# Two layers of softmax attention and gated linear attention with block products

A Trainium2 kernel in Tile, and a series of changes to it. Each change is traced through the code, then its result is given.

The kernel runs two layers over 512 tokens of width 2048, each with softmax attention heads, a gated linear attention path and an output projection. Weights stream in as `Job` objects whose `load`, `high` and `low` steps split each chunk into two F32R parts. `std_gemm` multiplies directly, and `fast_gemm` forms seven block products P1 to P7 and hands combined blocks to a consumer. Attention heads, the forget gate and the operand sums are Python generators in `tasks`, with short postponed steps in `delayed`; `pump` mixes them between the weight products. Tiles come from tagged pools with fixed slot counts, and the dependences recorded on tiles, with a few `tc.issue_after` edges, order the engines.

## The inputs

The reference program's inputs, by name, type and shape:

~~~text
x: float32 [1, 512, 2048]
w_in: float32 [2, 2048, 7184]
w_out: float32 [2, 2048, 2048]
g_pre: float32 [2, 2048]
g_post: float32 [2, 2048]
w_alpha: float32 [2, 16, 512]
b_alpha: float32 [2, 512]
g_gla: float32 [2, 1024]
g_att: float32 [2, 1024]
rel_bias: float32 [2, 8, 257]
~~~

## The kernel

This version passes the check below. Parts that the changes do not touch are left out, as marked.

~~~python
from contextlib import ExitStack, nullcontext
import concourse.bass as bass
import concourse.tile as tile
from concourse import mybir
from concourse._compat import with_exitstack
F32 = mybir.dt.float32
F32R = mybir.dt.float32r
BF16 = mybir.dt.bfloat16
AF = mybir.ActivationFunctionType
ALU = mybir.AluOpType
PSUM = bass.MemoryType.PSUM
DRAM = bass.MemoryType.DRAM
P = 128
L = 2
S = 512
D = 2048
W = 512
NT = S // P
KT = D // P
NCH = KT // 2
NB_IN = 14
NB = NB_IN + D // W
EPS = 1e-6
QS = 128 ** -0.5
NEG = -3.0e38
MASKED = -1.0e30
# ... lines 27 to 41 left out
):
    nc = tc.nc
    cpool = ctx.enter_context(tc.tile_pool(name="cpool", bufs=1))
    slots = ctx.enter_context(tc.tile_pool(name="slots", bufs=1))
    ring = ctx.enter_context(tc.tile_pool(name="ring", bufs=4))
    tmp = ctx.enter_context(tc.tile_pool(name="tmp", bufs=8))
    small = ctx.enter_context(tc.tile_pool(name="small", bufs=6))
    ps_mm = ctx.enter_context(tc.tile_pool(name="ps_mm", bufs=4, space=PSUM))
    ps_ax = ctx.enter_context(tc.tile_pool(name="ps_ax", bufs=4, space=PSUM))
    dpool = ctx.enter_context(tc.tile_pool(name="dpool", bufs=1, space=DRAM))
    def act_table(name):
        tc.keep_in_program_order(nc.scalar.preload_act_table_set(name))
    act_table("silu_and_others")
    serial = [0]
    def nm(s):
        serial[0] += 1
        return f"{s}_{serial[0]}"
    def slot(tag, shape, dtype=F32):
        return slots.tile([P] + shape, dtype, tag=tag, name=nm(tag))
    def rtile(tag, shape=(2, W), dtype=F32, bufs=4):
        return ring.tile([P] + list(shape), dtype, tag=tag, name=nm(tag), bufs=bufs)
    def t2(shape=(512,), dtype=F32):
        return tmp.tile([P] + list(shape), dtype, tag="t2", name=nm("t2"))
    def ev():
        return tmp.tile([P, 512], F32, tag="ev", name=nm("ev"), bufs=6)
    def sgt(shape):
        return tmp.tile([P] + shape, F32, tag="sg", name=nm("sg"), bufs=2)
    def sm(cols, tag="sm", bufs=None):
        return small.tile([P, cols], F32, tag=tag, name=nm(tag), **({"bufs": bufs} if bufs else {}))
    def aux():
        return ps_ax.tile([P, 512], F32, tag="ax", name=nm("ax"))
    def dram(shape, name):
        return dpool.tile(shape, F32, tag=name, name=name)
# ... lines 75 to 83 left out
    def flat(t):
        return t.bitcast(F32).rearrange("p a b -> p (a b)")
    def split(hi, lo, src):
        nc.scalar.copy(hi, src)
        nc.vector.tensor_tensor(out=lo, in0=src, in1=hi.bitcast(F32), op=ALU.subtract)
    def split_scaled(hi, lo, src, scale):
        nc.scalar.activation(hi, src, AF.Copy, scale=scale)
        nc.vector.scalar_tensor_tensor(
            out=lo, in0=src, scalar=scale, in1=hi.bitcast(F32), op0=ALU.mult, op1=ALU.subtract
        )
    gcol = cpool.tile([P, L * 2 * KT], F32, tag="gcol", name="gcol")
    cst = cpool.tile([P, 3 * P + 2], F32, tag="cst", name="cst")
    ident = cst[:, 0:P]
    chunk_ind = cst[:, 2 * P : 2 * P + 2]
    ones = cst[:, 2 * P + 2 : 3 * P + 2]
    mhalf = cpool.tile([P, 4], F32, tag="mhalf", name="mhalf")
    eps = cpool.tile([P, 1], F32, tag="eps", name="eps")
    later = cpool.tile([P, P], F32R, tag="later", name="later")
    CO = (0, 4, 1, 5, 2, 6, 3, 7)
    OO = (5, 4, 7, 6, 2, 3, 0, 1)
    PAIRS = ((GG0, GG1), (AV0, AV1), (QK01, QK23), (QK45, QK67), (GK, GQ), (GV0, GV1))
    W23 = (NB_IN + 2, NB_IN + 3)
    C_IN, C_END = (0, 1, 2, 3), (2, 3, 0, 1)
    MIDDLE = (("P6", 0), ("P3", 0), ("P6", 1), ("P3", 1), ("P6", 2), ("P6", 3), ("P3", 2), ("P3", 3))
    def products(cs, *names):
        return [(p, c) for p in names for c in cs]
    def middle(cs):
        return [(p, cs[i]) for p, i in MIDDLE]
    PROD = products(C_IN, "P1", "P5") + middle(C_IN) + products(C_IN, "P7", "P2", "P4")
    PROD_END = products(C_END, "P1", "P2", "P5")
    PROD_END += middle(C_END) + products(C_END, "P7", "P4")
    LEFT = {"P5": "S1", "P6": "S2", "P3": "S4", "P7": "S3", "P4": "A22"}
    last_evac = [None]
    last_cast, last_load, last_low, last_norm, last_state = [None], [None], [None], [None], [None]
# ... lines 118 to 120 left out
    class Job:
        def __init__(self, l, kind, c, b0, b1=None, pair=None):
            self.l, self.kind, self.c, self.b0, self.b1, self.pair = l, kind, c, b0, b1, pair
            self.a = None
        def fetch(self, tile_, blk, c):
            last_load[0] = nc.sync.dma_start(tile_, w[self.l, blk, c].rearrange("p (k n) -> p k n", k=2)).ins
            return tile_
        def load(self):
            k, c, p, b0, b1 = self.kind, self.c, self.pair, self.b0, self.b1
            end = b0 == W23[0]
            top, bottom = (c + 4, c) if end else (c, c + 4)
            if k == "std":
                i = done["load"]
                if i == 0:
# ... lines 135 to 153 left out
            elif k == "P5":
                p["r", c] = self.fetch(rtile("raw"), b1, top)
            elif k == "P6":
                p["r", c] = self.fetch(rtile("raw"), b1, bottom)
            elif k == "P7":
                p["r", c] = self.fetch(rtile("raw"), b0, top)
            elif k == "P2" or k == "P4" and end:
                p["r", c] = self.fetch(rtile("raw"), b0, bottom)
            src = (so_d if end else sa_d)[self.l].get((LEFT.get(k), c))
            if src is not None:
                until(lambda: (self.l, end, LEFT[k], c) in made)
                self.a = rtile("sa", (2, 512), F32R)
                nc.sync.dma_start(flat(self.a), src)
        def high(self):
            k, c, p = self.kind, self.c, self.pair
            if k == "std":
                src = self.raw
            else:
                h, r = p["H", c], p.get(("r", c))
                src = h if k in ("P1", "P5", "P6", "P4") else r
                if k in ("P5", "P6") or k == "P4" and self.b0 == W23[0]:
                    nc.vector.tensor_tensor(out=h, in0=h, in1=r, op=ALU.add)
                elif k == "P7":
                    with tc.issue_after(lows[-2]):
                        nc.vector.tensor_tensor(out=r, in0=h, in1=r, op=ALU.subtract)
            self.src = src
            self.wh = rtile("wh", dtype=F32R)
            if done["high"] == 0:
                nc.vector.tensor_copy(self.wh[:, 0, :], src[:, 0, :])
                last_cast[0] = nc.scalar.copy(self.wh[:, 1, :], src[:, 1, :]).ins
                return
            with tc.issue_after(last_evac[0]) if last_evac[0] else nullcontext():
                last_cast[0] = nc.scalar.copy(self.wh, src).ins
        def low(self):
            self.wl = rtile("wl", dtype=F32R, bufs=3)
            for kk in range(2) if done["low"] == 0 else (slice(0, 2),):
                last_low[0] = nc.vector.tensor_tensor(
                    out=self.wl[:, kk, :], in0=self.src[:, kk, :], in1=self.wh[:, kk, :].bitcast(F32), op=ALU.subtract
                ).ins
            lows.append(last_low[0])
            if self.kind == "P2" and self.b0 != W23[0]:
                h = self.pair["H", self.c]
                nc.vector.tensor_tensor(out=h, in0=h, in1=self.src, op=ALU.add)
    stream = []
    for l in range(L):
        for _ in range(min(l, 1) + 1):
            stream += [Job(l, "std", c, AG0) for c in CO]
        stream += [Job(l, "std", c, AG1) for c in CO]
        for b0, b1 in PAIRS:
            pr = {}
            stream += [Job(l, k, c, b0, b1, pr) for k, c in PROD]
        for b in (NB_IN, NB_IN + 1):
            stream += [Job(l, "std", c, b) for c in OO]
        pr = {}
        stream += [Job(l, k, c, *W23, pr) for k, c in PROD_END]
        stream += [Job(l, "std", c, NB_IN + 1) for c in OO]
    done = {"load": 0, "high": 0, "low": 0}
    cursor = [0]
    def prepare(what, n):
        while done[what] < min(n, len(stream)):
            getattr(stream[done[what]], what)()
            done[what] += 1
    def take(l, blk, kind, c):
        i = cursor[0]
        job = stream[i]
        assert (job.l, job.b0, job.kind, job.c) == (l, blk, kind, c)
        for what in ("load", "high", "low"):
            prepare(what, i + 1)
        cursor[0] += 1
        return job
    def ahead():
        i = cursor[0]
        for what, n in (("load", 3), ("high", 3), ("low", 3), ("load", 4), ("high", 4), ("load", 5)):
            if what != "load" and all(z.kind == "std" for z in stream[i + n - 2 : i + n]):
                n -= 1
            prepare(what, i + n)
# ... lines 230 to 245 left out
    def until(cond):
        while not cond():
            assert tasks or delayed
            pump(1)
    def drain():
        while tasks or delayed:
            pump(1)
    def beside(main, other, every):
        n = 0
        while True:
            try:
                next(main)
            except StopIteration:
                break
            n += 1
            if n % every == 0:
                next(other, None)
            yield
        yield from other
    class Pace:
        def __init__(self, rate, skip=0):
            self.rate, self.due, self.skip = rate, 0.0, skip
        def __call__(self):
            if self.skip > 0:
                self.skip -= 1
                return
            self.due += self.rate
            pump(int(self.due))
            self.due -= int(self.due)
    def std_gemm(l, blk, outs, chunks, operand, evac, rate=0.0, skip=0, lag=0, strict=False):
        pss = {o: ps_mm.tile([P, W], F32, tag="mm", name=nm("mm")) for o in outs}
# ... lines 277 to 306 left out
    A = {}
    roles = ["XY", "YX"]
    def fast_gemm(l, pair, consume, rate=0.0, skip=0, feature_major=False, after=None, end=False, scaled=True):
        b0 = pair[0]
        acc = {n: [ps_mm.tile([P, W], F32, tag="mm", name=nm("mm")) for _ in range(2)] for n in roles[0]}
# ... lines 312 to 321 left out
        def copies(name, src):
            keep[name] = []
            for t in range(2):
                e = ev()
                if scaled:
                    nc.scalar.activation(e, src[t], AF.Copy, scale=inv_rms(l, 2 * (name == "p5") + t))
                else:
                    nc.scalar.copy(e, src[t])
                keep[name].append(e)
        def combine(ps, h, t, kept, sign, op):
            def f(dst):
                if scaled:
                    r = (inv_rms if sign > 0 else neg_inv_rms)(l, 2 * h + t)
                    nc.vector.scalar_tensor_tensor(out=dst, in0=ps, scalar=r, in1=kept, op0=ALU.mult, op1=op)
                elif sign > 0:
                    nc.vector.tensor_tensor(out=dst, in0=ps, in1=kept, op=op)
                else:
                    nc.vector.tensor_tensor(out=dst, in0=kept, in1=ps, op=ALU.subtract)
            return f
        def finished(k, t):
            x_, y_ = acc["X"][t], acc["Y"][t]
            if k == "P3":
                consume(1, 0, t, None, combine(y_, 0, t, keep["x"][t], 1, ALU.subtract))
            elif k == "P7":
                consume(1, 1, t, None, combine(x_, 1, t, keep["p5"][t], -1, ALU.add))
            elif k == "P2":
                consume(0, 0, t, None, combine(acc[target[k]][t], 0, t, keep["p1"][t], 1, ALU.add))
            elif k == "P4" and end:
                consume(0, 1, t, None, combine(y_, 1, t, keep["x"][t], 1, ALU.add))
            elif k == "P4":
                consume(0, 1, t, x_, None)
# ... lines 353 to 381 left out
        for k, c in prod:
# ... lines 383 to 401 left out
            pace()
    def settled(src, comb):
        if comb is None:
            return src
        z = t2()
        comb(z)
        return z
    def rsqrt(out_r, v):
        return nc.gpsimd.tensor_tensor(out=out_r, in0=v, in1=mhalf[:, : v.shape[-1]], op=ALU.pow).ins
    def rms_scale(out_r, ms):
        v = sm(ms.shape[-1])
        nc.scalar.activation(v, ms, AF.Identity, bias=eps)
        return rsqrt(out_r, v)
    def square_sum(out_ss, pieces):
        n = len(pieces)
        ss = sm(5)
        nc.gpsimd.memset(ss[:, n : n + 1], EPS)
        for i, a in enumerate(pieces):
            j = t2((a.shape[-1],), BF16)
            nc.scalar.activation(j, a, AF.Square, scale=D ** -0.5, accum_out=ss[:, i : i + 1])
        nc.vector.tensor_reduce(out=out_ss, in_=ss[:, : n + 1], axis=mybir.AxisListType.X, op=ALU.add)
    A21 = ("g8", "g11", "g0", "g1")
    KEEP = ("g14", "g15", "g2", "g3")
    STAGE = ("g16", "g17", "g4", "g5")
    XS0 = (("g6", "g7"), ("g12", "g13"))
    XS1 = ("g9", "g10")
    def load_row(half, j, src, q):
# ... lines 429 to 433 left out
        else:
            row = [tmp.tile([P, 512], F32, tag=tag, name=nm(tag), bufs=2) for tag in ("bias", "bias", "sg", "sg")]
# ... lines 436 to 440 left out
    def load_tokens(half, src, q):
        return [load_row(half, j, src, q) for j in range(2)]
    def piece(row, c0, n):
        wd = row[0].shape[-1]
        return row[c0 // wd][:, c0 % wd : c0 % wd + n]
    full = {}
    columns = set()
    def full_tile(half, c):
        return rtile("H") if half == 0 else slot(KEEP[c], [2, 512])
    def load_columns(i, half):
        kh, c = divmod(CO[i], 4)
        if kh == 0:
            full[half, c] = full_tile(half, c)
        with tc.issue_after(last_load[0]) if last_load[0] else nullcontext():
            last_load[0] = nc.sync.dma_start(full[half, c][:, kh, :], xt[half, CO[i]]).ins
        columns.add(i)
    norm = [small.tile([P, 3, NT], F32, tag="norm", name=nm("norm"), bufs=2) for _ in range(L)]
    normed = set()
    def inv_rms(l, t):
        return norm[l][:, 0, t : t + 1]
    def neg_inv_rms(l, t):
        return norm[l][:, 1, t : t + 1]
    def rms(l, t):
        return norm[l][:, 2, t : t + 1]
    def token_norms(l, half, xs):
# ... lines 466 to 480 left out
        yield
    def norm_row(l, halves, n):
        z = t2((256 * len(halves),))
        for i, half in enumerate(halves):
            nc.sync.dma_start(
                z[0:n, i * 256 : (i + 1) * 256], r_d[l][half].rearrange("a b -> (a b)").partition_broadcast(n)
            )
        return z
# ... lines 489 to 526 left out
    def prep_half(l, half, xs):
        for ch in CO:
            yield from prep_chunk(l, half, ch, xs)
        yield from token_norms(l, half, xs)
    def prep_first():
        for i, ch in enumerate(CO):
            while i not in columns:
                yield
            for half in range(2):
                yield from prep_chunk(0, half, ch, None)
        for half in range(2):
            while (half, 1) not in rows:
                yield
            yield from token_norms(0, half, [rows[half, j] for j in range(2)])
    def make_sums(l, end, tags, parts, chunks=range(4)):
        stage = [0]
        dst = (so_d if end else sa_d)[l]
        def add(out, in0, in1, op):
            with tc.issue_after(last_state[0]) if end else nullcontext():
                nc.vector.tensor_tensor(out=out, in0=in0, in1=in1, op=op)
        def put(name, c, src):
            op = slot(tags[stage[0] % 4], [2, 512], F32R)
            stage[0] += 1
            with tc.issue_after(last_cast[0]):
                split(op[:, 0, :], op[:, 1, :], src)
            nc.gpsimd.dma_start(dst[name, c], flat(op))
            made.add((l, end, name, c))
        for c in chunks:
            a11, a12, a21, a22 = parts(c)
            yield
            add(a22, a21, a22, ALU.subtract)
            put("S1", c, a22)
            yield
            add(a21, a11, a21, ALU.subtract)
            put("S3", c, a21)
            yield
            add(a22, a22, a11, ALU.subtract)
            put("S2", c, a22)
            yield
            add(a12, a12, a22, ALU.add)
            put("S4", c, a12)
            yield
    def token_sums(l):
        return make_sums(l, False, STAGE, lambda c: (full[0, c][:, 0, :], full[0, c][:, 1, :], full[1, c][:, 0, :], full[1, c][:, 1, :]))
    def output_sums(l, chunks):
        def parts(c):
            tiles = [t2() for _ in range(4)]
            for half in range(2):
                nc.sync.dma_start(
                    tiles[2 * half].rearrange("p (k n) -> p k n", k=2),
                    of_att[l][c][:, :, half * 256 : (half + 1) * 256],
                )
                nc.sync.dma_start(tiles[2 * half + 1], of_gla[l][half, c])
            return tiles
        return make_sums(l, True, ("g0", "g1", "g2", "g3"), parts, chunks)
    nc.scalar.dma_start(gcol, g_cols)
    prepare("load", 1)
    with tc.issue_after(last_load[0]):
        last_load[0] = nc.sync.dma_start(cst, consts).ins
    prepare("load", 4)
    warm = t2((S,), BF16)
    nc.vector.memset(warm, 0.0)
    ps_w = aux()
    for i in range(10):
        nc.tensor.matmul(ps_w, warm[:, 0:P], warm, start=True, stop=True)
    nc.gpsimd.memset(mhalf, -0.5)
    nc.gpsimd.memset(eps, EPS)
    nc.vector.tensor_copy(later, cst[:, P : 2 * P])
    fg_weights = {}
    def load_forget_gate(l):
        wga = [slot(tag, [n, 96], F32R) for tag, n in (("g6", 10), ("g7", 6))]
        wga_f = t2((KT, 16))
        nc.sync.dma_start(wga_f, w_ga[l].rearrange("p (k r) -> p k r", k=KT))
        raw = slot("g12", [2, 512])
        fac = slot("g13", [2, 512], F32R)
        nc.sync.dma_start(raw[0:98, 0, :], w_alpha[l])
        nc.gpsimd.memset(raw[96:98, 1, :], 1.0)
        wal, gaT = fac[0:98, 0, :], fac[0:98, 1, :]
        yield
        for k0, tl in ((0, wga[0]), (10, wga[1])):
            n = tl.shape[1]
            parts = tl.rearrange("p k (g c r) -> p k g c r", g=3, c=2)
            for g in range(3):
                split(parts[:, :, g, 0, :], parts[:, :, g, 1, :], wga_f[:, k0 : k0 + n, :])
            yield
        nc.scalar.copy(wal, raw[0:98, 0, :])
        nc.vector.tensor_tensor(
            out=wal[64:97, :], in0=raw[64:97, 0, :], in1=wal[64:97, :].bitcast(F32), op=ALU.subtract
        )
        fg_weights[l] = (wga, raw, fac, wal, gaT)
        yield
    tasks.append(prep_first())
    tasks.append(load_forget_gate(0))
    def layer(l):
        last = l == L - 1
        if l:
            act_table("silu_and_others")
        def gate(half, q, t, src, scale=1.0):
            dst = t2()
            made_gate = nc.scalar.activation(dst, src, AF.Silu, scale=scale).ins
            nc.gpsimd.dma_start(sg_d[l][half][t * P : (t + 1) * P, q * W : (q + 1) * W], dst)
            return made_gate
        def gate_evac(half, q):
            def f(o, ps):
                until(lambda: (l, o // 2) in normed)
                return gate(half, q, o, ps, inv_rms(l, o))
            return f
        def gate_consume(j, h, t, src, comb):
            t += 2 * h
            gate(0, j, t, settled(src, comb), 1.0 if comb is not None else inv_rms(l, t))
        decay = []
        fgate = {}
        a_end = sm(32, "a_end", 2)
        def until_normed(half):
            assert (l, half) in normed
        def forget_gate():
            wga, raw, fac, wal, gaT = fg_weights[l]
            ps = aux()
            for half in range(2):
                for k in range(2 * KT):
                    kt, i = k // 2, k % 2
                    op = A[kt // 8, half, (kt // 2) % 4]
                    nc.tensor.matmul(
                        ps[0:96, half * 256 : (half + 1) * 256], wga[kt // 10][:, kt % 10, :],
                        op[:, i, (kt % 2) * 256 : (kt % 2 + 1) * 256],
# ... lines 652 to 655 left out
            until_normed(1)
            row = norm_row(l, (0, 1), 96)
            nc.vector.tensor_tensor(out=raw[0:96, 1, :], in0=ps[0:96, :], in1=row[0:96, :], op=ALU.mult)
            nc.scalar.copy(gaT, raw[0:98, 1, :])
            nc.vector.tensor_tensor(
                out=gaT[32:64, :], in0=raw[32:64, 1, :], in1=gaT[32:64, :].bitcast(F32), op=ALU.subtract
            )
            nc.gpsimd.dma_start(fac_d[l][0:98], flat(fac)[0:98])
            yield
        def forget_gate_decay():
            fac = slot("g8", [2, 512], F32R)
            nc.sync.dma_start(flat(fac)[0:98], fac_d[l][0:98])
            wal, gaT = fac[0:98, 0, :], fac[0:98, 1, :]
            yield
            ps_end = aux()
            def finish_tile(t, la, lah, lal):
                if t % 2 == 0:
                    decay.append(slot(f"g{9 + t // 2}", [2, 512]))
                ps_d = aux()
                nc.tensor.matmul(ps_d, later, lah, start=True, stop=False)
                nc.tensor.matmul(ps_d, later, lal, start=False, stop=True)
                for h in range(4):
                    nc.tensor.matmul(
                        ps_end[:, h * 8 + 2 * t : h * 8 + 2 * t + 2], la[:, h * P : (h + 1) * P], chunk_ind,
                        start=True, stop=True,
                    )
                nc.scalar.activation(decay[t // 2][:, t % 2, :], ps_d, AF.Exp)
            pend = []
            for t in range(NT):
                ps_g = aux()
                nc.tensor.matmul(ps_g, gaT[:, t * P : (t + 1) * P], wal, start=True, stop=True)
                e = t2()
                nc.scalar.activation(e, ps_g, AF.Abs)
                nc.scalar.activation(e, e, AF.Exp, scale=-1.0)
                nc.scalar.activation(e, e, AF.Ln, bias=ones[:, 0:1])
                la = t2()
                nc.vector.scalar_tensor_tensor(
                    out=la, in0=ps_g, scalar=0.0, in1=e, op0=ALU.min, op1=ALU.subtract
                )
                yield
                lah, lal = t2(dtype=F32R), t2(dtype=F32R)
                split(lah, lal, la)
                yield
                yield
                pend.append((t, la, lah, lal))
                if t:
                    finish_tile(*pend.pop(0))
                    yield
            for _ in range(4):
                yield
            finish_tile(*pend.pop(0))
            yield
            nc.scalar.activation(a_end, ps_end[:, 0:32], AF.Exp)
            fgate["done"] = True
            yield
        def operand_in(half, ch):
            key = (ch // 4, half, ch % 4)
            if key not in fresh:
                until(lambda: key in A)
                fresh.add(key)
            return A[key]
        fresh = set()
        if l:
            std_gemm(l, AG0, (0, 1), CO, operand_in, gate_evac(1, 0), rate=1.2)
            tasks.append(token_sums(l))
            tasks.append(forget_gate())
            std_gemm(l, AG0, (2, 3), CO, operand_in, gate_evac(1, 0), rate=0.8)
        else:
            tasks.append(token_sums(l))
            tasks.append(forget_gate())
            std_gemm(l, AG0, range(NT), CO, operand_in, gate_evac(1, 0), rate=1.0, lag=2)
        std_gemm(l, AG1, range(NT), CO, operand_in, gate_evac(1, 1), rate=1.3, lag=2)
        drain()
        fast_gemm(l, PAIRS[0], gate_consume)
        act_table("natural_log_exp_and_others")
        av = {}
        AVT = {1: ("g0", "g1"), 0: ("g2", "g3")}
        def av_consume(j, h, t, src, comb):
            if (j, h) not in av:
                av[j, h] = slot(AVT[j][h], [2, 512])
            dst = av[j, h][:, t, :]
            if comb is None:
                nc.scalar.activation(dst, src, AF.Copy, scale=inv_rms(l, 2 * h + t))
            else:
                comb(dst)
        fast_gemm(l, PAIRS[1], av_consume)
        biases = {}
        HEADS = (2, 3, 0, 1, 6, 7, 4, 5)
        def load_bias(n):
            if n >= 8:
                return
            b = tmp.tile([P, 512], F32, tag="bias", name=nm("bias"), bufs=2)
            src = rel[l, HEADS[n]]
            nc.sync.dma_start(b, bass.AP(tensor=src.tensor, offset=src.offset + 127, ap=[[639, P], [1, 512]]))
            nc.vector.memset(b[0:64, 448:512], MASKED)
            biases[HEADS[n]] = b
        heads_done = set()
        turned = {}
        class Head:
            def __init__(self, hd, qk, s):
                self.hd = hd
                self.qh, self.ql, self.kh, self.kl = (z[:, s, :] for z in qk)
                self.lsum, self.ss = sm(4), sm(4)
                self.prob, self.pt = {}, {}
                self.ps_o = None
            def scores(self, i):
                lk = (i + 1) * P
                n = max(lk, 256)
                t = slice(i * P, (i + 1) * P)
                ps = aux()
                nc.tensor.matmul(ps[:, :n], self.qh[:, t], self.kh[:, :n], start=True, stop=False)
                nc.tensor.matmul(ps[:, :n], self.qh[:, t], self.kl[:, :n], start=False, stop=False)
                nc.tensor.matmul(ps[:, :n], self.ql[:, t], self.kh[:, :n], start=False, stop=True)
                pr = self.prob[i] = t2((lk,))
                nc.scalar.activation(pr, biases[self.hd][:, 512 - lk : 512], AF.Copy, scale=rms(l, i))
                nmx = sm(1)
                nc.vector.tensor_tensor_reduce(
                    out=pr, in0=ps[:, :lk], in1=pr, op0=ALU.add, op1=ALU.min,
                    scale=neg_inv_rms(l, i), scalar=-NEG, accum_out=nmx,
                )
                nc.scalar.activation(pr, pr, AF.Exp, bias=nmx, scale=-1.0, accum_out=self.lsum[:, i : i + 1])
                if i == 0:
                    self.el = sm(4)
                    nc.vector.scalar_tensor_tensor(
                        out=self.el, in0=self.lsum, scalar=EPS, in1=self.lsum, op0=ALU.mult, op1=ALU.mult
                    )
                    load_bias(HEADS.index(self.hd) + 2)
            def trans(self, i):
                lk = (i + 1) * P
                ps = aux()
                for j in range(i + 1):
                    nc.tensor.transpose(ps[:, j * P : (j + 1) * P], self.prob[i][:, j * P : (j + 1) * P], ident)
                pt = self.pt[i] = t2((lk,))
                if i % 2:
                    nc.scalar.copy(pt, ps[:, :lk])
                else:
                    nc.vector.tensor_copy(pt, ps[:, :lk])
            def mix(self, i):
                hd = self.hd
                if self.ps_o is None:
                    self.ps_o = aux()
                    self.sg = sgt([4, P])
                    nc.sync.dma_start(
                        self.sg, sg_d[l][1][:, hd * P : (hd + 1) * P].rearrange("(t p) c -> p t c", p=P)
                    )
                o = self.ps_o[:, i * P : (i + 1) * P]
                for j in range(i + 1):
                    nc.tensor.matmul(
                        o, self.pt[i][:, j * P : (j + 1) * P],
                        av[hd // 4, j // 2][:, j % 2, (hd % 4) * P : (hd % 4 + 1) * P],
                        start=(j == 0), stop=(j == i),
                    )
            def squares(self):
                for i in range(NT):
                    jk = t2((P,), BF16)
                    nc.scalar.activation(
                        jk, self.ps_o[:, i * P : (i + 1) * P], AF.Square, scale=P ** -0.5,
                        accum_out=self.ss[:, i : i + 1],
                    )
            def gate(self):
                v, cf = sm(4), sm(4)
                nc.vector.tensor_tensor(out=v, in0=self.ss, in1=self.el, op=ALU.add)
                rsqrt(cf, v)
                for i in range(NT):
                    dst = self.sg[:, i, :]
                    nc.vector.scalar_tensor_tensor(
                        out=dst, in0=self.ps_o[:, i * P : (i + 1) * P], scalar=cf[:, i : i + 1], in1=dst,
                        op0=ALU.mult, op1=ALU.mult,
                    )
            def turn(self):
                c, kk = self.hd // 2, self.hd % 2
                if kk == 0:
                    turned[c] = [slot(tag, [2, 512], F32R) for tag in ("g16", "g17")]
                ps = aux()
                for t in range(NT):
                    nc.tensor.transpose(ps[:, t * P : (t + 1) * P], self.sg[:, t, :], ident)
                kt = 8 + self.hd
                f = t2()
                nc.scalar.activation(
                    f, ps, AF.Copy, scale=gcol[:, l * 2 * KT + KT + kt : l * 2 * KT + KT + kt + 1]
                )
                nc.gpsimd.dma_start(of_att[l][c][:, kk, :], f)
                ks = slice(kk * 256, (kk + 1) * 256)
                for half in range(2):
                    z = turned[c][half]
                    split(z[:, 0, ks], z[:, 1, ks], f[:, half * 256 : (half + 1) * 256])
                    if kk and (half or c != HEADS[-1] // 2):
                        nc.gpsimd.dma_start(oa_d[l][half, c], flat(z))
        ORDER = (
            "aS3 aS2 aS1 aS0 aT3 bS3 aT2 aP3 bS2 aT1 aP2 bS1 aT0 aP1 bS0 aP0 aQ - aG "
            "bT3 bT2 bP3 bT1 bP2 bT0 bP1 bP0 bQ - bG"
        ).split()
        def attend(hd, qk):
            heads = {"a": Head(hd, qk, 0), "b": Head(hd + 1, qk, 1)}
            def turn(h):
                h.turn()
                if h.hd % 2:
                    heads_done.add(hd)
            for _ in range(5 if hd == HEADS[0] else 0):
                yield
            for step in ORDER:
                if step == "-":
                    yield
                    continue
                h = heads[step[0]]
                if step[1] == "S":
                    h.scores(int(step[2]))
                elif step[1] == "T":
                    h.trans(int(step[2]))
                elif step[1] == "P":
                    h.mix(int(step[2]))
                elif step[1] == "Q":
                    h.squares()
                else:
                    h.gate()
                    delayed.append([8, lambda h=h: turn(h)])
                yield
        QKT = {(0, 1): ("g4", "g5", "g6", "g7"), (0, 0): ("g8", "g9", "g10", "g11"),
               (1, 1): ("g12", "g13", "g14", "g15"), (1, 0): ("g4", "g5", "g6", "g7")}
        def qk_consume(p):
            sets = {}
            def f(j, h, b, src, comb):
                if j not in sets:
                    if (p, j) == (1, 0):
                        until(lambda: 2 in heads_done)
                    sets[j] = [slot(tag, [2, 512], F32R) for tag in QKT[p, j]]
                z = settled(src, comb).rearrange("p (f n) -> p f n", f=2)
                hs = slice(h * 256, (h + 1) * 256)
                hi, lo = sets[j][2 * b][:, :, hs], sets[j][2 * b + 1][:, :, hs]
                if b == 0:
                    split_scaled(hi, lo, z, QS)
                else:
                    nc.vector.tensor_tensor(
                        out=z, in0=z, in1=norm_row(l, (h,), P).unsqueeze(1).to_broadcast([P, 2, 256]), op=ALU.mult
                    )
                    split(hi, lo, z)
                if h and b:
                    tasks.append(attend(4 * p + 2 * j, sets[j]))
            return f
        load_bias(0)
        load_bias(1)
        fast_gemm(l, PAIRS[2], qk_consume(0), rate=2.1, feature_major=True, scaled=False)
        fast_gemm(l, PAIRS[3], qk_consume(1), rate=2.1, feature_major=True, scaled=False)
        until(lambda: 0 in heads_done)
        tasks.insert(0, forget_gate_decay())
        kdh, kdl, gqT = [], [], []
        def transpose_q(t, z):
            yield
            ps = aux()
            for f in range(4):
                nc.tensor.transpose(ps[:, f * P : (f + 1) * P], z[:, f * P : (f + 1) * P], ident)
            for i in range(2):
                nc.scalar.activation(
                    gqT[i][:, :, t * P : (t + 1) * P],
                    ps[:, i * 256 : (i + 1) * 256].rearrange("p (f n) -> p f n", f=2), AF.Copy, scale=QS,
                )
            yield
        def kq_consume(j, h, t, src, comb):
            z = settled(src, comb)
            if j:
                if not gqT:
                    until(lambda: 6 in heads_done)
                    gqT.extend(slot(tag, [2, 512]) for tag in ("g12", "g13"))
                tasks.insert(0, transpose_q(2 * h + t, z))
                return
            if not kdh:
                until(lambda: "done" in fgate)
                kdh.extend(slot(tag, [2, 512], F32R) for tag in ("g8", "g11"))
                kdl.extend(slot(tag, [2, 512], F32R) for tag in ("g14", "g15"))
            if comb is None:
                kd, z = z, t2()
                nc.vector.scalar_tensor_tensor(
                    out=z, in0=kd, scalar=inv_rms(l, 2 * h + t), in1=decay[h][:, t, :], op0=ALU.mult, op1=ALU.mult
                )
            else:
                nc.vector.tensor_tensor(out=z, in0=z, in1=decay[h][:, t, :], op=ALU.mult)
            split(kdh[h][:, t, :], kdl[h][:, t, :], z)
        fast_gemm(l, PAIRS[4], kq_consume, rate=2.1)
        gla_done = set()
        og = {}
        class Unit:
            def __init__(self, h, p, gvh, gvl, prev):
                self.h, self.p, self.gvh, self.gvl = h, p, gvh, gvl
                self.st = slot(f"g{9 + p}", [4, 256])
                self.prev = prev.st[:, 3, :] if p else None
            def outer(self):
                h, p = self.h, self.p
                hk = slice(h * P, (h + 1) * P)
                hv = slice((h % 2) * 256, (h % 2 + 1) * 256)
                self.ps_u = [aux(), aux()]
                for tt in range(2):
                    ops = []
# ... lines 948 to 958 left out
            def states(self):
                h, p = self.h, self.p
                tag = "sg" if (2 * h + p) % 2 else "bias"
                self.sg = tmp.tile([P, 2, 256], F32, tag=tag, name=nm(tag), bufs=2)
# ... lines 963 to 991 left out
            def norm(self):
                ss, self.r = sm(2), sm(2)
                for tt in range(2):
                    j = t2((256,), BF16)
                    nc.scalar.activation(
                        j, self.ps_o[:, tt * 256 : (tt + 1) * 256], AF.Square, scale=256 ** -0.5,
                        accum_out=ss[:, tt : tt + 1],
                    )
                last_norm[0] = rms_scale(self.r, ss)
            def gate(self):
                for tt in range(2):
                    nc.vector.scalar_tensor_tensor(
                        out=self.sg[:, tt, :], in0=self.ps_o[:, tt * 256 : (tt + 1) * 256],
                        scalar=self.r[:, tt : tt + 1], in1=self.sg[:, tt, :], op0=ALU.mult, op1=ALU.mult,
                    )
# ... lines 1007 to 1031 left out
            def new(k):
                h, p = 2 * j + k // 2, k % 2
                units.append(Unit(h, p, gvh, gvl, units[-1] if p else None))
                units[-1].outer()
# ... lines 1036 to 1058 left out
        def early_sums():
            while not {(p, h) for p in range(2) for h in (2, 3)} <= set(og):
                yield
            yield from output_sums(l, (2,3,))
        gvh, gvl = {}, {}
        GV = {1: ("g4", "g5", "g6", "g7"), 0: ("g0", "g1", "g2", "g3")}
        passed = set()
        op_att = {}
        def fetch_operands(k, c):
# ... lines 1068 to 1074 left out
            if k == "P4":
                i = OO[c] - 4
                op_att[1, i] = rtile("sa", (2, 512), F32R)
                nc.sync.dma_start(flat(op_att[1, i]), oa_d[l][1, i])
        def gv_consume(j, h, t, src, comb):
            z = settled(src, comb)
            if (j, h) not in gvh:
# ... lines 1082 to 1093 left out
        def operand_out(half, ch):
            if ch >= 4:
                return op_att[half, ch - 4]
            until(lambda: (half, ch) in og)
            return og[half, ch]
        ys = {}
        ssy = {}
        YS = (("g8", "g11", "g14", "g15"), ("g0", "g1", "g2", "g3"))
        def load_gain(n):
            gp = t2()
            src = g_post[l, n * W : (n + 1) * W]
            nc.sync.dma_start(gp, bass.AP(tensor=src.tensor, offset=src.offset, ap=[[0, P], [1, W]]))
            return gp
# ... lines 1107 to 1119 left out
        def out_evac(n):
            gp = load_gain(n)
            def f(o, ps, squared=None):
                project(o, n, ps, gp, squared)
            return f
# ... lines 1125 to 1139 left out
        def finish(pair, xs):
            p4 = next(i for i, z in enumerate(stream) if z.l == l and z.b0 == W23[0] and z.kind == "P4")
            while done["low"] < p4 + 4:
                yield
            for j in range(2):
                yield from finish_token(2 * pair + j, xs[j])
            if not last:
                yield from prep_half(l + 1, pair, xs)
                if pair == 0:
                    yield from load_forget_gate(l + 1)
# ... lines 1150 to 1158 left out
        for c in range(4):
            A[0, 0, c], A[1, 0, c], A[1, 1, c] = op_att[0, c], og[0, c], og[1, c]
        def w_consume(j, h, t, src, comb):
            project(2 * h + t, 2 + j, settled(src, comb), gains[j])
            if (j, h, t) == (1, 0, 1):
                for i in range(8):
                    del A[i // 4, 0, i % 4]
                tasks.append(finish(0, xs0))
        def fetch_last(k, c):
            if k == "P4":
                i = OO[C_END.index(c)] - 4
                op_att[1, i] = rtile("sa", (2, 512), F32R)
                nc.sync.dma_start(flat(op_att[1, i]), oa_d[l][1, i])
# ... lines 1172 to 1175 left out
        def last_evac(o, ps):
            if not last:
                project_last(o, ps)
                return
            steps = finish_token(o, xs1[o - 2])
            project_last(o, ps, lambda: next(steps))
            for _ in steps:
                pass
# ... lines 1184 to 1190 left out
_OUTS = [((S, D), "float32")]
def kernel(**inputs):
# ... lines 1193 to 1227 left out
    for name, a in arrays_in.items():
        a = np.ascontiguousarray(a)
        arrays[f"in_{name}_dram"] = a
        args.append(nc.dram_tensor(f"in_{name}_dram", a.shape, mybir.dt.from_np(a.dtype), kind="ExternalInput").ap())
    for i, (shape, dtype) in enumerate(_OUTS):
        args.append(nc.dram_tensor(f"out_{i}_dram", shape, mybir.dt.from_np(np.dtype(dtype)), kind="ExternalOutput").ap())
# ... lines 1234 to 1238 left out
~~~

## The check

Each version is built for the chip and then run in the instruction-level simulator with its race detector on. The run must end, and the outputs must be finite and agree with the reference within bounds. A version can fail by a data race (a PSUM bank conflict among them), a semaphore race, a deadlock, NaN or inf, wrong values, a read of memory that it has not written, or a refusal by the build. The simulator fills memory that was never written with NaN and refuses most reads of bytes that still belong to an earlier tile. Tile gives a tile its slot at its first write; tiles of one tag take their slots in the order in which the code first writes them, while other ready work may be reordered; a deadlock over slots is found when the kernel is built.

## Change 1, to the kernel above

~~~diff
--- before.py
+++ after.py
@@ -99,6 +99,7 @@
     mhalf = cpool.tile([P, 4], F32, tag="mhalf", name="mhalf")
     eps = cpool.tile([P, 1], F32, tag="eps", name="eps")
     later = cpool.tile([P, P], F32R, tag="later", name="later")
+    chunk_sel = cpool.tile([P, NT, 8], F32R, tag="chunk_sel", name="chunk_sel")
     CO = (0, 4, 1, 5, 2, 6, 3, 7)
     OO = (5, 4, 7, 6, 2, 3, 0, 1)
     PAIRS = ((GG0, GG1), (AV0, AV1), (QK01, QK23), (QK45, QK67), (GK, GQ), (GV0, GV1))
@@ -592,6 +593,9 @@
     nc.gpsimd.memset(mhalf, -0.5)
     nc.gpsimd.memset(eps, EPS)
     nc.vector.tensor_copy(later, cst[:, P : 2 * P])
+    nc.gpsimd.memset(chunk_sel.bitcast(F32), 0.0)
+    for t in range(NT):
+        nc.vector.tensor_copy(chunk_sel[:, t, 2 * t : 2 * t + 2], chunk_ind)
     fg_weights = {}
     def load_forget_gate(l):
         wga = [slot(tag, [n, 96], F32R) for tag, n in (("g6", 10), ("g7", 6))]
@@ -674,10 +678,10 @@
                 ps_d = aux()
                 nc.tensor.matmul(ps_d, later, lah, start=True, stop=False)
                 nc.tensor.matmul(ps_d, later, lal, start=False, stop=True)
-                for h in range(4):
+                for i, part in enumerate((lah, lal)):
                     nc.tensor.matmul(
-                        ps_end[:, h * 8 + 2 * t : h * 8 + 2 * t + 2], la[:, h * P : (h + 1) * P], chunk_ind,
-                        start=True, stop=True,
+                        ps_end[0:8, :], chunk_sel[:, t, :], part,
+                        start=(t == 0 and i == 0), stop=(t == NT - 1 and i == 1),
                     )
                 nc.scalar.activation(decay[t // 2][:, t % 2, :], ps_d, AF.Exp)
             pend = []
@@ -705,7 +709,13 @@
                 yield
             finish_tile(*pend.pop(0))
             yield
-            nc.scalar.activation(a_end, ps_end[:, 0:32], AF.Exp)
+            ends = t2()
+            nc.scalar.copy(ends[0:8], ps_end[0:8, :])
+            yield
+            ps = aux()
+            for h in range(4):
+                nc.tensor.transpose(ps[:, h * 8 : (h + 1) * 8], ends[0:8, h * P : (h + 1) * P], ident[0:8, 0:8])
+            nc.scalar.activation(a_end, ps[:, 0:32], AF.Exp)
             fgate["done"] = True
             yield
         def operand_in(half, ch):
@@ -760,7 +770,7 @@
                 self.ps_o = None
             def scores(self, i):
                 lk = (i + 1) * P
-                n = max(lk, 256)
+                n = lk
                 t = slice(i * P, (i + 1) * P)
                 ps = aux()
                 nc.tensor.matmul(ps[:, :n], self.qh[:, t], self.kh[:, :n], start=True, stop=False)
~~~

The change sums the forget gate's chunk ends with `chunk_sel` matmuls over `lah` and `lal` into `ps_end[0:8, :]`, transposes the copy `ends` into `a_end`'s layout, and sets the score width `n` to `lk`. Two things are to be checked: whether `ps_end` keeps one intact accumulation from the first tile to the last, and whether `chunk_sel` is written in a form that the F32R matmuls accept.

`ps_end = aux()` is a [P, 512] F32 tile, 2 KiB per partition, so it occupies one bank; `ps_d` and `ps_g` are separate `aux()` tiles. `finish_tile` runs for t = 0 to 3 with two parts: eight matmuls, each writing all 512 columns of `ps_end[0:8, :]`. Only t = 0, i = 0 has `start`. By the Trainium skill's page "PSUM — Partial Sum Buffer", that one clears the written bits of its bank and quadrant and the later ones add. Row 2t + c thus collects `lah` plus `lal` over chunk c of tile t. The transposes put these eight rows at columns 8h to 8h + 7, the 32 columns that the exponential reads.

`chunk_sel` is first zeroed through `bitcast(F32)`, by a memset. `nc.vector.tensor_copy` then writes columns 2t and 2t + 1 of each slice into the F32R tile, as the line for `later` does. All 32 columns are defined, columns 2t and 2t + 1 of each slice in F32R form.

In `scores`, `n = lk` writes exactly the `ps[:, :lk]` that the reduction reads.

Verdict: it passes the check.

Result: the version passed the check.

## Change 2, on top of change 1

~~~diff
--- before.py
+++ after.py
@@ -678,10 +678,10 @@
                 ps_d = aux()
                 nc.tensor.matmul(ps_d, later, lah, start=True, stop=False)
                 nc.tensor.matmul(ps_d, later, lal, start=False, stop=True)
-                for i, part in enumerate((lah, lal)):
+                for h in range(4):
                     nc.tensor.matmul(
-                        ps_end[0:8, :], chunk_sel[:, t, :], part,
-                        start=(t == 0 and i == 0), stop=(t == NT - 1 and i == 1),
+                        ps_end[:, h * 8 + 2 * t : h * 8 + 2 * t + 2], la[:, h * P : (h + 1) * P], chunk_ind,
+                        start=True, stop=True,
                     )
                 nc.scalar.activation(decay[t // 2][:, t % 2, :], ps_d, AF.Exp)
             pend = []
@@ -777,11 +777,10 @@
                 nc.tensor.matmul(ps[:, :n], self.qh[:, t], self.kl[:, :n], start=False, stop=False)
                 nc.tensor.matmul(ps[:, :n], self.ql[:, t], self.kh[:, :n], start=False, stop=True)
                 pr = self.prob[i] = t2((lk,))
-                nc.scalar.activation(pr, biases[self.hd][:, 512 - lk : 512], AF.Copy, scale=rms(l, i))
                 nmx = sm(1)
                 nc.vector.tensor_tensor_reduce(
-                    out=pr, in0=ps[:, :lk], in1=pr, op0=ALU.add, op1=ALU.min,
-                    scale=neg_inv_rms(l, i), scalar=-NEG, accum_out=nmx,
+                    out=pr, in0=ps[:, :lk], in1=biases[self.hd][:, 512 - lk : 512], op0=ALU.add, op1=ALU.min,
+                    scale=-1.0, scalar=-NEG, accum_out=nmx,
                 )
                 nc.scalar.activation(pr, pr, AF.Exp, bias=nmx, scale=-1.0, accum_out=self.lsum[:, i : i + 1])
                 if i == 0:
@@ -882,30 +881,33 @@
                 yield
         QKT = {(0, 1): ("g4", "g5", "g6", "g7"), (0, 0): ("g8", "g9", "g10", "g11"),
                (1, 1): ("g12", "g13", "g14", "g15"), (1, 0): ("g4", "g5", "g6", "g7")}
+        def turn_qk(qk, t, z):
+            ps = aux()
+            for f in range(4):
+                nc.tensor.transpose(ps[:, f * P : (f + 1) * P], z[:, f * P : (f + 1) * P], ident)
+            qh, ql, kh, kl = (y[:, :, t * P : (t + 1) * P] for y in qk)
+            q, k = (ps[:, b * 256 : (b + 1) * 256].rearrange("p (s n) -> p s n", s=2) for b in range(2))
+            split_scaled(qh, ql, q, QS)
+            split(kh, kl, k)
         def qk_consume(p):
             sets = {}
-            def f(j, h, b, src, comb):
+            def f(j, h, t, src, comb):
                 if j not in sets:
                     if (p, j) == (1, 0):
                         until(lambda: 2 in heads_done)
                     sets[j] = [slot(tag, [2, 512], F32R) for tag in QKT[p, j]]
-                z = settled(src, comb).rearrange("p (f n) -> p f n", f=2)
-                hs = slice(h * 256, (h + 1) * 256)
-                hi, lo = sets[j][2 * b][:, :, hs], sets[j][2 * b + 1][:, :, hs]
-                if b == 0:
-                    split_scaled(hi, lo, z, QS)
-                else:
-                    nc.vector.tensor_tensor(
-                        out=z, in0=z, in1=norm_row(l, (h,), P).unsqueeze(1).to_broadcast([P, 2, 256]), op=ALU.mult
-                    )
-                    split(hi, lo, z)
-                if h and b:
-                    tasks.append(attend(4 * p + 2 * j, sets[j]))
+                z = settled(src, comb)
+                if comb is None:
+                    z = t2()
+                    nc.scalar.activation(z, src, AF.Copy, scale=inv_rms(l, 2 * h + t))
+                delayed.append([2, lambda: turn_qk(sets[j], 2 * h + t, z)])
+                if h and t:
+                    delayed.append([2, lambda: tasks.append(attend(4 * p + 2 * j, sets[j]))])
             return f
         load_bias(0)
         load_bias(1)
-        fast_gemm(l, PAIRS[2], qk_consume(0), rate=2.1, feature_major=True, scaled=False)
-        fast_gemm(l, PAIRS[3], qk_consume(1), rate=2.1, feature_major=True, scaled=False)
+        fast_gemm(l, PAIRS[2], qk_consume(0), rate=2.1)
+        fast_gemm(l, PAIRS[3], qk_consume(1), rate=2.1)
         until(lambda: 0 in heads_done)
         tasks.insert(0, forget_gate_decay())
         kdh, kdl, gqT = [], [], []
~~~

The change restores the per-head `la` by `chunk_ind` matmuls into `ps_end`, and makes query and key token-major, with `inv_rms` applied earlier and transposes in `turn_qk`. Two things are to be checked: whether every element of `ps_end[0:8, :]` that the copy to `ends` reads has been written, and whether every delayed `turn_qk` fills its part of `sets[j]` before `attend` reads it.

In `finish_tile` the matmuls write `ps_end[:, h * 8 + 2 * t : h * 8 + 2 * t + 2]`. With h and t each from 0 to 3, that is columns 0 to 31. `nc.scalar.copy(ends[0:8], ps_end[0:8, :])`, kept from the version it starts from, reads columns 0 to 511. `aux()` tiles share four one-bank slots, and `ps_end` takes its slot at its first write, in `finish_tile` for t = 0, after score tiles and `ps_g` have filled banks of that tag. Columns 32 to 511, 480 of 512, still belong to an earlier tile, so the copy's read is refused.

There is a second fault. Partitions 0 to 7 now hold features instead of chunks, so a chip would compute a wrong `a_end`. The copy is met first, because the transposes read its output.

Each call of `f` has its own `h`, `t` and `z`, and its `turn_qk` entry joins `delayed` with count 2 ahead of the entry that appends `attend`. That place is not what breaks.

Verdict: it reads memory that it has not written, or goes out of bounds.

Result: the version read memory that it had not written, or went out of bounds.

~~~text
RuntimeError: Attempt to read data for psum tensor ax_833_4142 (id: 99) accessed memory that's potentially conflicting with
  - ax_834_4143 (line 72, id: 100)
~~~

## Change 3, to the kernel above

~~~diff
--- before.py
+++ after.py
@@ -705,7 +705,13 @@
                 yield
             finish_tile(*pend.pop(0))
             yield
-            nc.scalar.activation(a_end, ps_end[:, 0:32], AF.Exp)
+            ends = t2()
+            nc.scalar.copy(ends[0:8], ps_end[0:8, :])
+            yield
+            ps = aux()
+            for h in range(4):
+                nc.tensor.transpose(ps[:, h * 8 : (h + 1) * 8], ends[0:8, h * P : (h + 1) * P], ident[0:8, 0:8])
+            nc.scalar.activation(a_end, ps[:, 0:32], AF.Exp)
             fgate["done"] = True
             yield
         def operand_in(half, ch):
~~~

The change replaces the direct exponential of `ps_end[:, 0:32]` with a copy of `ps_end[0:8, :]` to `ends`, four transposes into a new `aux()` tile, and an exponential of that tile. Two things are to be checked: whether the transposed columns carry the values that `a_end` expects at each head and chunk, and whether the matmuls in `finish_tile` write all of `ps_end[0:8, :]`.

`finish_tile` multiplies `la[:, h * P : (h + 1) * P]` by `chunk_ind`, so feature d of head h lands on partition d, and chunk c of tile t in column 8h + 2t + c. The new transposes take `ends[0:8, h * P : (h + 1) * P]`, which presumes chunks on partitions 0 to 7 and head h's features in columns 128h to 128h + 127. The two layouts disagree: rows 0 to 7 are eight features of 128. `a_end` would be wrong on a chip as well.

The matmuls cover, for h and t from 0 to 3, only columns 0 to 31 of `ps_end`. `nc.scalar.copy(ends[0:8], ps_end[0:8, :])` reads 512 columns. `ps_end` is first written in `finish_tile` for t = 0, after earlier `aux()` tiles such as `ps_g` have filled all 512 columns of banks in the same four slots. Columns 32 to 511 therefore hold bytes of an earlier tile.

The copy stands before the transposes, so this read is refused before the wrong layout can show in a value.

Verdict: it reads memory that it has not written, or goes out of bounds.

Result: the version read memory that it had not written, or went out of bounds.

~~~text
RuntimeError: Attempt to read data for psum tensor ax_824_4743 (id: 84) accessed memory that's potentially conflicting with
  - ax_825_4744 (line 72, id: 85)
~~~

## Change 4, on top of change 1

This one passes the check and is taken as given; later changes start from it.

~~~diff
--- before.py
+++ after.py
@@ -777,11 +777,10 @@
                 nc.tensor.matmul(ps[:, :n], self.qh[:, t], self.kl[:, :n], start=False, stop=False)
                 nc.tensor.matmul(ps[:, :n], self.ql[:, t], self.kh[:, :n], start=False, stop=True)
                 pr = self.prob[i] = t2((lk,))
-                nc.scalar.activation(pr, biases[self.hd][:, 512 - lk : 512], AF.Copy, scale=rms(l, i))
                 nmx = sm(1)
                 nc.vector.tensor_tensor_reduce(
-                    out=pr, in0=ps[:, :lk], in1=pr, op0=ALU.add, op1=ALU.min,
-                    scale=neg_inv_rms(l, i), scalar=-NEG, accum_out=nmx,
+                    out=pr, in0=ps[:, :lk], in1=biases[self.hd][:, 512 - lk : 512], op0=ALU.add, op1=ALU.min,
+                    scale=-1.0, scalar=-NEG, accum_out=nmx,
                 )
                 nc.scalar.activation(pr, pr, AF.Exp, bias=nmx, scale=-1.0, accum_out=self.lsum[:, i : i + 1])
                 if i == 0:
@@ -882,30 +881,33 @@
                 yield
         QKT = {(0, 1): ("g4", "g5", "g6", "g7"), (0, 0): ("g8", "g9", "g10", "g11"),
                (1, 1): ("g12", "g13", "g14", "g15"), (1, 0): ("g4", "g5", "g6", "g7")}
+        def turn_qk(qk, t, z):
+            ps = aux()
+            for f in range(4):
+                nc.tensor.transpose(ps[:, f * P : (f + 1) * P], z[:, f * P : (f + 1) * P], ident)
+            qh, ql, kh, kl = (y[:, :, t * P : (t + 1) * P] for y in qk)
+            q, k = (ps[:, b * 256 : (b + 1) * 256].rearrange("p (s n) -> p s n", s=2) for b in range(2))
+            split_scaled(qh, ql, q, QS)
+            split(kh, kl, k)
         def qk_consume(p):
             sets = {}
-            def f(j, h, b, src, comb):
+            def f(j, h, t, src, comb):
                 if j not in sets:
                     if (p, j) == (1, 0):
                         until(lambda: 2 in heads_done)
                     sets[j] = [slot(tag, [2, 512], F32R) for tag in QKT[p, j]]
-                z = settled(src, comb).rearrange("p (f n) -> p f n", f=2)
-                hs = slice(h * 256, (h + 1) * 256)
-                hi, lo = sets[j][2 * b][:, :, hs], sets[j][2 * b + 1][:, :, hs]
-                if b == 0:
-                    split_scaled(hi, lo, z, QS)
-                else:
-                    nc.vector.tensor_tensor(
-                        out=z, in0=z, in1=norm_row(l, (h,), P).unsqueeze(1).to_broadcast([P, 2, 256]), op=ALU.mult
-                    )
-                    split(hi, lo, z)
-                if h and b:
-                    tasks.append(attend(4 * p + 2 * j, sets[j]))
+                z = settled(src, comb)
+                if comb is None:
+                    z = t2()
+                    nc.scalar.activation(z, src, AF.Copy, scale=inv_rms(l, 2 * h + t))
+                delayed.append([2, lambda: turn_qk(sets[j], 2 * h + t, z)])
+                if h and t:
+                    delayed.append([2, lambda: tasks.append(attend(4 * p + 2 * j, sets[j]))])
             return f
         load_bias(0)
         load_bias(1)
-        fast_gemm(l, PAIRS[2], qk_consume(0), rate=2.1, feature_major=True, scaled=False)
-        fast_gemm(l, PAIRS[3], qk_consume(1), rate=2.1, feature_major=True, scaled=False)
+        fast_gemm(l, PAIRS[2], qk_consume(0), rate=2.1)
+        fast_gemm(l, PAIRS[3], qk_consume(1), rate=2.1)
         until(lambda: 0 in heads_done)
         tasks.insert(0, forget_gate_decay())
         kdh, kdl, gqT = [], [], []
~~~

## Change 5, on top of change 4

~~~diff
--- before.py
+++ after.py
@@ -777,10 +777,11 @@
                 nc.tensor.matmul(ps[:, :n], self.qh[:, t], self.kl[:, :n], start=False, stop=False)
                 nc.tensor.matmul(ps[:, :n], self.ql[:, t], self.kh[:, :n], start=False, stop=True)
                 pr = self.prob[i] = t2((lk,))
+                nc.scalar.activation(pr, biases[self.hd][:, 512 - lk : 512], AF.Copy, scale=rms(l, i))
                 nmx = sm(1)
                 nc.vector.tensor_tensor_reduce(
-                    out=pr, in0=ps[:, :lk], in1=biases[self.hd][:, 512 - lk : 512], op0=ALU.add, op1=ALU.min,
-                    scale=-1.0, scalar=-NEG, accum_out=nmx,
+                    out=pr, in0=ps[:, :lk], in1=pr, op0=ALU.add, op1=ALU.min,
+                    scale=neg_inv_rms(l, i), scalar=-NEG, accum_out=nmx,
                 )
                 nc.scalar.activation(pr, pr, AF.Exp, bias=nmx, scale=-1.0, accum_out=self.lsum[:, i : i + 1])
                 if i == 0:
~~~

The change puts back into `scores` the activation that writes the bias times `rms` to `pr`, and the `neg_inv_rms` scale of the reduction that reads `pr`. Two things are to be checked: whether `pr` is fully written before the reduction reads it in place, and whether the query's `inv_rms` enters each score exactly once, counting what `qk_consume` applies.

`pr` is `t2((lk,))`, and the restored activation reads `biases[self.hd][:, 512 - lk : 512]`, which is lk columns, so it writes all of `pr`. The reduction names `pr` as `in1` and as `out` with the same elements, and its read depends on the activation's write. The in-place use is sound.

In the version it starts from, `qk_consume` already makes `z` with `inv_rms(l, 2 * h + t)` on every token row, by `combine` or by the activation where `comb is None`. `turn_qk` transposes that, so `ps` holds q·k with the query's and the key's factor. The reduction now multiplies by `neg_inv_rms(l, i)`, the query tile's factor again. The bias comes out right, because `rms` times `inv_rms` is one, but the product term becomes q·k · `inv_rms`(q)² · `inv_rms`(k).

That extra factor scales the product term against the bias and changes the differences between the scores of one query. Subtracting the maximum and normalising remove a shift, not a factor, so wherever `inv_rms` differs from one the probabilities, and the outputs, are wrong.

Verdict: it gives wrong values.

Result: the version gave wrong values.

~~~text
output 0 (1, 512, 2048): relative error 8.809e-02 (under 2e-2 is asked for); farthest at (0, 307, 1846): 0.339339017868042 for -0.49148666858673096
~~~
